# A change to a kernel

A Trainium2 kernel in raw Bass. Each change is traced through the code before it is run; then its result is given, and at the end why.

## The inputs

From the reference program:

~~~python
D_MODEL = 1024
BATCH = 1
SEQ = 256
DEPTH = 2
GRID_W = 64
HEAD_DIM = 128
ATTN_WIDTH = D_MODEL
N_HEADS = ATTN_WIDTH // HEAD_DIM
N_KV_HEADS = 2
GROUP = N_HEADS // N_KV_HEADS
KV_WIDTH = N_KV_HEADS * HEAD_DIM
Q_BLOCK = 128
ROPE_THETA = 10000.0
ROPE_HALF = HEAD_DIM // 2
POOL_WINDOWS = (2, 4, 8, 16)
N_POOL_GROUPS = 4
POOL_WIDTH = D_MODEL // 2
POOL_GROUP_DIM = POOL_WIDTH // N_POOL_GROUPS
IN_COLS = ATTN_WIDTH + 2 * KV_WIDTH + POOL_WIDTH + 2 * D_MODEL
N_PEER_HEADS = 8
PEER_QUERY_DIM = 512
SUBKEY_DIM = PEER_QUERY_DIM // 2
N_KEYS = 128
N_EXPERTS = N_KEYS * N_KEYS
PEER_TOPK = 16
TOKEN_BLOCK = 128
N_ADA = 6
EPS = 1e-6
CTX_LEN = 256
N_HEADS_2 = 16
HEAD_DIM_2 = D_MODEL // N_HEADS_2
D_FF = 2816
N_MIXERS = 2
NA_KH_MAX = 8
NA_KW = 16
NA_QC = 16
NA_KBW = 2 * NA_KW
CONV_W = 3
ROPE_BASE = 10000.0
N_MOD = 9
N_NA_LAYERS = (DEPTH + N_MIXERS - 1) // N_MIXERS
N_CONV_LAYERS = DEPTH // N_MIXERS
DN_ALPHA = (2.0 * DEPTH) ** 0.25
LN_EPS = 1e-6
def setup_inputs(seed=0):
    out = dict(first_inputs(seed))
    for name, value in second_inputs(seed + 1).items():
        if name != "x":
            out[name + "_2"] = value
    return out
def setup_inputs(seed=0):
    import zlib
    import numpy as np
    out = dict(_drawn_inputs(seed))
    spreads = {}
    factors = {'ada_b': 3.935,
     'norm_mix_w': 3.745,
     'q_norm_w': 8.0,
     'k_norm_w': 8.0,
     'pool_scale': 4.09,
     'norm_ffn_w': 2.795,
     'ctx_2': 200.0,
     'ada_b_2': 4.44,
     'na_rpb_2': 64.0,
     'c_ctx_2': 8.0}
    for name, (base, spread) in spreads.items():
        noise = np.random.default_rng([zlib.crc32(name.encode()), seed]).standard_normal(out[name].shape)
        drawn = base * np.exp(spread * noise) if base else spread * noise
        out[name] = jnp.asarray(drawn.astype(out[name].dtype))
    for name, factor in factors.items():
        out[name] = (out[name] * factor).astype(out[name].dtype)
    return out
~~~

## The kernel

This version passes the check below. Parts that the changes do not touch are left out, as marked.

~~~python
from collections import namedtuple
import numpy as np
import concourse.bass as bass
from concourse import mybir
from concourse.alu_op_type import AluOpType as ALU
F32 = mybir.dt.float32
F32R = mybir.dt.float32r
U32 = mybir.dt.uint32
ACT = mybir.ActivationFunctionType
AX = mybir.AxisListType
P = 128
D = 1024
KT = D // P
T = 256
TT = T // P
DEPTH = 2
GRID_W = 64
# ... lines 18 to 22 left out
PEER_HEADS, TOPK, KEYS = 8, 16, 128
LISTS = 2 * PEER_HEADS
QK_HEADS = HEADS + KV_HEADS
HEADS2, HEAD_DIM2 = 16, 64
FF_TILES = 22
ROWS = T // GRID_W
NA_KW = 16
# ... lines 30 to 121 left out
    at, out = 0, {}
# ... lines 123 to 129 left out
    at, out = 0, {}
# ... lines 131 to 142 left out
        self.at = {}
    def __call__(self, name, k=1):
        self.at[name] = self.at.get(name, 0) + k
        return self.at[name]
def build(nc, ctx, stream, columns, tables, x_in, ctx_in, rpb, h_spill, out):
    stages, ring, _ = plan()
    place = {(st.name, k): q for q, (st, k) in ring.items()}
    made = operands_made()
# ... lines 151 to 154 left out
    def sem(name):
        return ctx.enter_context(nc.semaphore(name))
    X = sb("X", [P, KT, T])
    XH = sb("XH", [P, KT, T], F32R)
    XL = sb("XL", [P, KT, T], F32R)
# ... lines 160 to 163 left out
    side = sb("side", [P, 3072])
# ... lines 165 to 169 left out
    HOT = BATCH * P
# ... lines 171 to 173 left out
    HS = side[:, 5 * HOT:5 * HOT + 2 * T].rearrange("p (n w) -> p n w", w=T)
    arena_at = -(-nc.sbuf_base // 32) * 32
    arena = sb("arena", [P, T * KEYS])
# ... lines 177 to 179 left out
    ident = sb("ident", [P, P])
    iota = sb("iota", [P, P])
    mean_d = sb("mean_d", [P, P])
    head_pick = sb("head_pick", [P, 2 * QK_HEADS - 1])
    eps = sb("eps", [P, 1])
    cs = sb("cs", [P, 3, KT])
    mod1 = sb("mod1", [P, DEPTH, 48])
    mod2 = sb("mod2", [P, DEPTH, 72, 2])
    mod2_flat = mod2[:, :, :, :].rearrange("p l n c -> p (l n c)")
    scale = sb("scale", [P, KT])
    coef = sb("coef", [P, 2, KT])
    view_coef = sb("view_coef", [P, 2, KT])
    routed = sb("routed", [P, 3, T])
    rows = sb("rows", [P, 2 * KT * P // 4])
    GROUPS, GROUP = 4, 32
# ... lines 195 to 201 stand in the diff
    def tiles(at, n, w=T):
        return arena[:, at:at + n * w].rearrange("p (n w) -> p n w", w=w)
    def spread(view, n):
        return view.unsqueeze(1).broadcast_to([P, n, view.shape[-1]])
    def column(name, k=0, n=1):
        at = col_at[name][0]
        return cols[:, at + k:at + k + n]
    gates = arena[:, :].rearrange("p (t j) -> p t j", j=KEYS)
    PROJ, SQ, QW, ROT, ROPED, RMS = 0, 8192, 10752, 13312, 15872, 18432
# ... lines 211 to 214 left out
    MODUL, ATTNO = 12288, 8192
# ... lines 216 to 221 left out
    QT, KTL, VT, KTC, VTC, TMP, VNAT = 16384, 18432, 20480, 22528, 24576, 26624, 28672
    ZSQ = VNAT
# ... lines 224 to 249 left out
    tables_loaded = sem("tables_loaded")
# ... lines 251 to 255 left out
    block_turned = sem("block_turned")
    block_placed = sem("block_placed")
    mod_ready = sem("mod_ready")
# ... lines 259 to 268 stand in the diff
    centred = sem("centred")
    act_fn = sem("act_fn")
    ah_ready = sem("ah_ready")
# ... lines 272 to 274 left out
    space_free = sem("space_free")
# ... lines 276 to 294 left out
    sum_copied = [sem(f"sum_copied{i}") for i in range(TT)]
# ... lines 296 to 303 left out
    onehots_ready = sem("onehots_ready")
    unweighted_ready = sem("unweighted_ready")
    weighted_ready = sem("weighted_ready")
# ... lines 307 to 312 stand in the diff
    gate_banks_free = sem("gate_banks_free")
    evacuated = sem("evacuated")
    view_step = sem("view_step")
    view_ready = sem("view_ready")
# ... lines 317 to 320 left out
    SLOTS = 4
    BATCHES = T // BATCH
    block = ctx.enter_context(nc.Block())
# ... lines 324 to 329 stand in the diff
    @block.sync
    def _(sp):
        seen = Seen()
# ... lines 333 to 341 left out
        sp.dma_start(ident[:, :], tables[:, tab_at["ident"][0]:tab_at["ident"][0] + P]).then_inc(prepared, 16)
        sp.dma_start(iota[:, :], tables[:, tab_at["iota"][0]:tab_at["iota"][0] + P]).then_inc(prepared, 16)
        sp.dma_start(X[:, :, :], x_in).then_inc(x_loaded, 16)
        def load_h(l, j):
            sp.dma_start(HV[:, j % 4, :], h_spill[j, :, :]).then_inc(h_loaded[j % 4], 16)
        def load_values(l):
            st = stages[f"expert_v.{l}"]
            sp.wait_ge(onehots_free, 2 + BATCHES * (l + 1))
            for j in range(8):
                if j >= 4:
                    sp.wait_ge(gate_done, KEYS * l + j - 3)
                sp.wait_ge(h_stored[j % 2], 16 * (KEYS // 2 * l + j // 2 + 1))
                load_h(l, j)
                load(st.q + j)
            for n in range(2):
                sp.wait_ge(h_stored[n], 16 * KEYS // 2 * (l + 1))
            with sp.Fori(0, KEYS // 4 - 2) as i:
                for b in range(4):
                    sp.wait_ge(gate_done, KEYS * l + 8 + b - 3 + 4 * i)
# ... lines 361 to 397 left out
        for k in range(0, KT, 2):
            sp.wait_ge(x_done, KT * DEPTH + k + 2)
            sp.dma_start(out[:, k:k + 2, :], X[:, k:k + 2, :]).then_inc(stored, 16)
        sp.wait_ge(stored, 16 * KT // 2)
    @block.gpsimd
    def _(pool):
        pool.memset(mean_d[:, :], 1.0 / D).then_inc(constants_set, 1)
        pool.memset(eps[:, :], EPS).then_inc(constants_set, 1)
# ... lines 406 to 411 left out
        for l in range(DEPTH):
            if l:
                pool.wait_ge(space_free, l)
            pool.dma_start(A(TAB1, 2 * T + P + POOL_GROUPS * T),
                           tables[:, at1:at1 + 2 * T + P + POOL_GROUPS * T]).then_inc(tables_loaded, 16)
            U = stages[f"expert_u.{l}"]
# ... lines 418 to 423 stand in the diff
        for qb in range(TT):
            for r2 in range(2):
                row = 2 * qb + r2
                dst = arena[64 * r2:64 * r2 + 64, BIAS + qb * HEADS2 * T:BIAS + (qb + 1) * HEADS2 * T]
                pool.dma_start(dst.rearrange("p (h r) -> p h r", h=HEADS2),
                               rpb[:, :, (7 - row) * GRID_W:(7 - row + ROWS) * GRID_W]).then_inc(bias_loaded, 16)
        pool.wait_ge(xl_ready, made["ffn.0.0"])
        pool.tensor_scalar(tiles(CTX, KT), tiles(CTX, KT), ALPHA, None, ALU.mult).then_inc(view_ready, 1)
        for n, name in enumerate(("ffn.0.0.x", "qkv", "ffn.0.1", "ffn.1.0", "conv_in", "ffn.1.1")):
            pool.wait_ge(xl_ready, made[name])
            pool.wait_ge(view_coef_ready, n + 1)
            for k in range(KT):
                pool.wait_ge(view_step, KT * n + k + 1)
                pool.tensor_scalar(X[:, k, :], X[:, k, :], view_coef[:, 1, k:k + 1], None, ALU.add)\
                    .then_inc(view_ready, 1)
    @block.scalar
    def _(act):
        seen = Seen()
        steps = Steps()
        raws = {}
        def hi(st, k, i=0, per=0):
            s, q = st.s + k, place[st.name, k]
            for half in range(2):
# ... lines 447 to 450 left out
                act.activation(wh[:, n % 4, :], raw[:, q % 4, HALF * half:HALF * (half + 1)],
                               ACT.Copy).then_inc(hi_ready, 1)
# ... lines 453 to 460 left out
            def step(k, i, per):
                hi(st, k + 1, i, per)
                take(k, i, per)
# ... lines 464 to 482 left out
        def to_arena(at, func=ACT.Copy, scale=1.0):
# ... lines 484 to 487 left out
        def pairs(st, nin, func, hooks=None, then=None, opened=False):
# ... lines 489 to 492 left out
            def first(j, i, body):
# ... lines 494 to 525 left out
        def operand(ks, source, shift=None, pair=first_pair):
            for k in ks:
                act.wait_ge(m_ready, seen("m_ready"))
                if shift is None:
                    act.activation(pair[0][:, k, :], source[:, k, :], ACT.Copy).then_inc(xh_ready, 1)
                else:
                    act.activation(pair[0][:, k, :], source[:, k, :], ACT.Identity, bias=shift(k)).then_inc(xh_ready, 1)
        def squares(view, sq, semaphore, name):
            for k in range(KT):
                if name is not None:
                    act.wait_ge(semaphore, seen(name))
                act.activation(A(sq + k * T, T), view[:, k, :], ACT.Square).then_inc(squares_ready, 1)
        def root(bank, dst):
            act.wait_ge(stat_ready, seen("stat_ready"))
# ... lines 540 to 554 stand in the diff
                act.activation(token_sums[:, 0, HALF * half:HALF * (half + 1)], banks[half][:, :],
                               ACT.Copy).then_inc(sum_copied[0], 1)
        act.wait_ge(prepared, 48)
        act.wait_ge(constants_set, 5)
        for k, name in enumerate(("c", "c_2", "c_ctx")):
            last = act.activation(cs[:, k, :], column(name, 0, KT), ACT.Silu)
# ... lines 561 to 564 left out
        act.activation(vectors[:, :, 2], cs[:, 0, :], ACT.Copy).then_inc(silu_ready, 1)
        def copy_block(n, used):
            act.wait_ge(raw_used, used)
            act.activation(rows[:, (n % 2) * BLOCK:(n % 2 + 1) * BLOCK], banks[6 + n % 2][:, 0:BLOCK],
                           ACT.Copy).then_inc(block_copied, 1)
        def place_block(n, nv, dst):
# ... lines 571 to 573 left out
            act.activation(dst.rearrange("p (g f v) -> p g f v", f=2, v=nv), turned[:, :, :, row:row + nv],
                           ACT.Copy).then_inc(block_placed, 1)
# ... lines 576 to 579 left out
        rms = A(RMS, T)
        modul = tiles(MODUL, KT)
# ... lines 582 to 587 left out
        hi(stages["w_in.0"], 0)
        hi(stages["w_in.0"], 1)
        act.wait_ge(x_loaded, 16)
# ... lines 591 to 597 stand in the diff
            act.wait_ge(group_free, 2 + st.g + QK_HEADS)
            act.activation(tiles(SQ, QK_HEADS), tiles(PROJ, QK_HEADS), ACT.Square).then_inc(head_squares, 1)
            product(st, to_arena(PROJ), 12, 14)
            act.wait_ge(v_transposed, seen("v_transposed"))
            act.activation(A(VN, 512), banks[7][:, :], ACT.Copy).then_inc(v_ready, 1)
            act.wait_ge(head_sums, l + 1)
            act.activation(arena[0:QK_HEADS, RMS:RMS + T], banks[6][0:QK_HEADS, 0:T], ACT.Sqrt,
                           bias=eps[0:QK_HEADS, 0:1]).then_inc(head_rms, 1)
# ... lines 606 to 608 left out
            def exps(h):
# ... lines 610 to 612 left out
                for qb in range(TT):
                    if hh >= 2:
                        act.wait_ge(transposed, hh - 1)
                    act.activation(A(PR + (h % 2) * 512 + qb * T, T), banks[(0, 1, 4, 5)[h % 4]][:, qb * T:(qb + 1) * T],
                                   ACT.Exp, bias=small[:, o + 2 + qb:o + 3 + qb], scale=softmax_scale,
                                   accum_out=small[:, o + 4 + qb:o + 5 + qb]).then_inc(exp_done, 1)
            exps(0)
            exps(1)
            for h in range(HEADS):
# ... lines 622 to 625 left out
                act.activation(A(PT + (h % 2) * 512, 512), banks[2 + h % 2][:, :], ACT.Copy).then_inc(pt_copied, 1)
# ... lines 627 to 629 left out
                act.activation(XH[:, h, :], banks[6 + h % 2][:, 0:T], ACT.Copy).then_inc(xh_ready, 1)
# ... lines 631 to 639 left out
            operand(range(KT), modul)
            def square_tile(k, bank, released):
                act.wait_ge(group_free, released)
                act.activation(arena[:, bass.ds(SQ + k * T, T)].unsqueeze(1), X[:, bass.ds(k, 1), :],
# ... lines 644 to 650 stand in the diff
            for c in range(4):
                if c == 3:
                    hi(U, 0)
                for tt in range(TT):
                    if tt == 0:
# ... lines 656 to 658 left out
                    act.activation(A(SCORES + tt * LISTS * KEYS + c * 512, 512), banks[6 + tt][:, :],
                                   ACT.Copy).then_inc(route_evacuated, 1)
            def row_highs(j, i=0):
                act.wait_ge(gate_done, KEYS * l + j + 1 + 4 * i)
                if j >= 2:
                    act.wait_ge(halves_free, SLOTS + 2 * (V.s + j - 2 + 1) + 8 * i)
                act.activation(AH[:, j % 2, :], AP_[:, j % 2, :], ACT.Copy).then_inc(row_high, 1)
            first, first_block = l * BATCHES, 6 + BLOCKS_PER_LAYER * l
            used = stages[MIXED_ADA[l][0]].r
            for u in range(KEYS):
# ... lines 669 to 674 left out
                if 0 <= b < BATCHES:
                    act.wait_ge(unweighted_ready, first + b + 1)
                    act.wait_ge(onehots_free, first + b + 1)
# ... lines 678 to 683 left out
                if l or u >= 2:
                    act.wait_ge(h_stored[u % 2], 16 * (KEYS // 2 * l + u // 2))
                act.activation(HS[:, u % 2, :], banks[4 + (U.g + u) % 2][:, 0:T], ACT.Gelu).then_inc(group_free, 1)
                b = u - GATES_FROM - 2
                if 0 <= b < BATCHES:
                    act.wait_ge(onehots_free, 2 + first + b + 1)
                    act.activation(A(b * HOT, HOT), banks[b % 2][:, :], ACT.Copy).then_inc(gate_banks_free, 1)
# ... lines 691 to 694 left out
                if n is not None:
                    place_block(first_block + n, *block_home(first_block + n))
                if u in EXP_AT:
                    act.wait_ge(top_shifted, seen("top_shifted"))
                    w = A(CHOICES + 384 * EXP_AT.index(u) + 256, P)
# ... lines 700 to 712 stand in the diff
            hi(stages["ffn.0.0" if l else "w_in.1"], 1)
        ctx_tiles, modul, rms = tiles(CTX, KT), tiles(TMP, KT), A(RMS2, T)
        def shift_of(l, base, side):
            return lambda k: mod2[:, l, base + k:base + k + 1, side]
        shift = lambda k: coef[:, 1, k:k + 1]
        def stream_root(bank, updates):
            if updates:
                act.wait_ge(view_ready, 1 + KT * updates)
            root(bank, rms)
        def layer_norm(updates, func=ACT.Silu):
# ... lines 723 to 732 stand in the diff
            hooks[6 + n] = lambda n=n: operand((2 * n, 2 * n + 1), modul, shift_of(0, 0, 0), second_pair)
        pairs(stages["ffn.0.0"], 2, ACT.Silu, hooks, then=stages["ffn.0.0.x"], opened=True)
        def context_squares():
            seen("stat_ready")
            squares(ctx_tiles, ZSQ, centred, "centred")
# ... lines 738 to 755 left out
        def values(kts):
            for kt in kts:
                for c in range(2):
                    act.wait_ge(v_transposed, seen("v_transposed"))
                    act.activation(A(VNAT + kt * D + c * 512, 512), banks[6 + c][:, :], ACT.Copy).then_inc(v_ready, 1)
# ... lines 761 to 765 left out
        def exps2(h):
# ... lines 767 to 769 left out
            for qb in range(TT):
                if h >= 2:
                    act.wait_ge(transposed, DEPTH * HEADS + 2 * (h - 1))
                act.activation(A(PR2 + (h % 2) * 1024 + qb * 512, 512), banks[4 * (h % 2) + qb][:, :], ACT.Exp,
                               bias=small[:, o + 2 + qb:o + 3 + qb], scale=1.0,
# ... lines 775 to 819 left out
    def _(dve):
        seen = Seen()
        steps = Steps()
        tt_op = dve.tensor_tensor
        MUL, ADD, SUB = ALU.mult, ALU.add, ALU.subtract
        def step(ins):
            ins.then_inc(dve_step, steps.one())
        def settle():
            dve.wait_ge(dve_step, steps.n)
        def lo(st, k, i=0, per=0):
            s, q = st.s + k, place[st.name, k]
            for half in range(2):
                n = 2 * s + half
                dve.wait_ge(hi_ready, n + 1 + 2 * per * i)
                tt_op(wl[:, n % 4, :], raw[:, q % 4, HALF * half:HALF * (half + 1)], wh[:, n % 4, :].bitcast(F32),
                      SUB).then_inc(lo_ready, 1)
# ... lines 836 to 868 left out
        def pairs(st, nin, combine, hooks=None, then=None, opened=False):
# ... lines 870 to 873 left out
            def first(j, i, body):
# ... lines 875 to 917 left out
        def rest(ks, source, shift=None, pair=first_pair):
            for k in ks:
                dve.wait_ge(xh_ready, seen("xh_ready"))
                high = pair[0][:, k, :].bitcast(F32)
                if shift is None:
                    tt_op(pair[1][:, k, :], source[:, k, :], high, SUB).then_inc(xl_ready, 1)
                else:
                    dve.scalar_tensor_tensor(pair[1][:, k, :], source[:, k, :], shift(k), high, ADD,
                                             SUB).then_inc(xl_ready, 1)
        def scaled(ks, src, dst, factor, over=None):
            for k in ks:
# ... lines 929 to 932 left out
                ins.then_inc(m_ready, 1)
        def operand(src, dst, factor, shift, over=None, pair=first_pair):
            scaled((0, 1), src, dst, factor, over)
            for k in range(KT):
                rest((k,), dst, shift, pair)
                if k + 2 < KT:
                    scaled((k + 2,), src, dst, factor, over)
        def invert(rms):
# ... lines 941 to 951 stand in the diff
            if weight is not None:
                step(tt_op(dst, dst, weight, MUL))
                settle()
        def add_bias(l, which, placed):
            dve.wait_ge(block_placed, placed)
            if which == 1:
                step(tt_op(mod1[:, l, :], mod1[:, l, :], column(f"ada_b.{l}", 0, 48), ADD))
# ... lines 959 to 962 left out
        def stream_sum(factor, view, semaphore):
# ... lines 964 to 967 left out
            for k in range(KT):
                if k % 2 == 0:
                    dve.wait_ge(sum_turned, seen("sum_turned"))
                dve.scalar_tensor_tensor(view[:, k, :], turned_sum(k), factor(k), view[:, k, :], MUL,
                                         ADD).then_inc(semaphore, 1)
# ... lines 973 to 978 stand in the diff
            if l == 0:
                add_bias(0, 1, 6)
            shift1, scale1, gate1 = (lambda k, a=a: mod1[:, l, a + k:a + k + 1] for a in (0, 8, 16))
            shift2, _, _ = (lambda k, a=a: mod1[:, l, a + k:a + k + 1] for a in (24, 32, 40))
            modul = tiles(MODUL, KT)
            factor = lambda k: scale[:, k:k + 1]
            if l == 0:
# ... lines 986 to 993 stand in the diff
            dve.wait_ge(tables_loaded, 16 * (l + 1))
            dve.tensor_scalar(A(QW, 8 * T), A(PROJ, 8 * T), column(f"q_norm.{l}"), None, MUL).then_inc(weighted, 1)
            dve.tensor_scalar(A(QW + 8 * T, 2 * T), A(PROJ + 8 * T, 2 * T), column(f"k_norm.{l}"), None,
                              MUL).then_inc(weighted, 1)
# ... lines 998 to 1004 left out
            dve.reciprocal(inverse, inverse).then_inc(head_inverse, 1)
            product(st, None, 16, 17)
            for c in range(5):
                dve.wait_ge(swapped, seen("swapped"))
                tt_op(tiles(SQ + 512 * c, 2), banks[TURN_BANKS[c]][:, :].rearrange("p (n w) -> p n w", w=T),
                      spread(sin1, 2), MUL).then_inc(turned_used, 1)
# ... lines 1011 to 1024 left out
            for c in range(5):
                dve.wait_ge(inverse_spread, 5 * l + c + 1)
                tt_op(A(ROPED + 512 * c, 512), A(ROT + 512 * c, 512), banks[TURN_BANKS[c]][:, :],
                      MUL).then_inc(roped, 1)
# ... lines 1029 to 1063 left out
            for h in range(HEADS):
# ... lines 1065 to 1068 left out
                dve.wait_ge(xh_ready, seen("xh_ready"))
                tt_op(XL[:, h, :], banks[6 + h % 2][:, 0:T], XH[:, h, :].bitcast(F32), SUB).then_inc(xl_ready, 1)
# ... lines 1071 to 1073 left out
            for g in range(POOL_GROUPS):
                dve.tensor_scalar(modul[:, g, :], banks[g // 2][:, (g % 2) * T:(g % 2 + 1) * T],
                                  column(f"pool_scale.{l}", g), None, MUL).then_inc(m_ready, 1)
# ... lines 1077 to 1089 left out
            for b in range(4):
# ... lines 1091 to 1093 left out
                for k in (2 * b, 2 * b + 1):
                    tt_op(modul[:, k, :], tiles(ATTNO, KT)[:, k, :], A(PROJ + (24 + k) * T, T), ADD)\
                        .then_inc(m_ready, 1)
                if b:
                    rest((2 * b - 2, 2 * b - 1), modul)
            rest((KT - 2, KT - 1), modul)
            product(stages[f"w_out.{l}"], residual(lambda k: mod1[:, l, bass.ds(16 + k, 1)]),
# ... lines 1101 to 1108 stand in the diff
            fed = [1]
            def feed():
                lo(U, fed[0])
                fed[0] += 1
            for tt in range(TT):
                RI, RJ, RW = (CHOICES + 384 * tt + P * n for n in range(3))
                scores = tiles(SCORES + tt * LISTS * KEYS, LISTS, KEYS)
# ... lines 1116 to 1200 left out
            for tt in range(TT):
# ... lines 1202 to 1207 left out
                tt_op(w3, w3, small[:, 8:16].unsqueeze(2).broadcast_to([P, PEER_HEADS, TOPK]),
                      MUL).then_inc(choices_ready, 1)
                dve.wait_ge(choices_ready, TT * l + tt + 1)
# ... lines 1211 to 1223 left out
            first = l * BATCHES
            keys = spread(iota[:, :], BATCH)
            for b in range(BATCHES):
                feed()
                if b or l:
                    dve.wait_ge(weighted_ready, first + b)
                tt_op(batch(unweighted), keys, over_tokens(0, b), ALU.is_equal).then_inc(unweighted_ready, 1)
                dve.wait_ge(onehots_free, first + b + 1)
# ... lines 1232 to 1234 left out
            def gated(j, i=0, more=0):
                dve.wait_ge(h_loaded[j % 4], 16 * (KEYS // 4 * l + j // 4 + 1) + 16 * i)
                tt_op(AP_[:, j % 2, :].unsqueeze(2), HV[:, j % 4, :].unsqueeze(2),
                      gates[:, :, bass.ds(j + more, 1)], MUL).then_inc(gate_done, 1)
            def row_lows(j, i=0):
                dve.wait_ge(row_high, KEYS * l + j + 1 + 4 * i)
                if j >= 2:
                    dve.wait_ge(halves_free, SLOTS + 2 * (V.s + j - 2 + 1) + 8 * i)
                tt_op(AL[:, j % 2, :], AP_[:, j % 2, :], AH[:, j % 2, :].bitcast(F32), SUB).then_inc(row_ready, 1)
            if l == 0:
                add_bias(1, 1, 12)
                scale_plus_one(scale[:, :], mod1[:, 1, 8:16], column("norm_mix.1", 0, KT))
# ... lines 1247 to 1252 stand in the diff
            row_lows(0)
            gated(1)
# ... lines 1255 to 1290 stand in the diff
                dve.memset(view_coef[:, 1, :], 0.0).then_inc(view_coef_ready, 1)
            else:
                dve.tensor_scalar(view_coef[:, 1, :], column(bias, 0, KT), ALPHA, None, MUL)\
                    .then_inc(view_coef_ready, 1)
            settle()
        def residual_factor(l, base, side, res):
            step(dve.tensor_scalar(scale[:, :], modulation(l, base, 2, side), res, None, MUL))
            settle()
        def centre(view, tile_wise=True):
            dve.wait_ge(stat_ready, seen("stat_ready"))
            for k in range(KT):
                tt_op(view[:, k, :], view[:, k, :], banks[6][:, 0:T], SUB).then_inc(centred, 1)
            seen("stat_ready")
        def update_view(ks):
            for k in ks:
                dve.scalar_tensor_tensor(X[:, k, :], X[:, k, :], view_coef[:, 0, k:k + 1], rms, MUL, MUL)\
# ... lines 1307 to 1316 stand in the diff
        def pieces(at, src, over, shift, pair):
            out = {}
            for n in range(5):
                def piece(n=n):
                    if n:
                        rest((2 * n - 2, 2 * n - 1), modul, shift, pair)
# ... lines 1323 to 1336 left out
        dve.wait_ge(view_ready, 1)
# ... lines 1338 to 1352 left out
        dve.wait_ge(view_ready, 1 + KT)
# ... lines 1354 to 1373 left out
        def rope2(at, cos, sin, c, n):
# ... lines 1375 to 1378 left out
            tt_op(x, banks[c][:, :].rearrange("p (n w) -> p n w", w=T), spread(sin, 2), MUL).then_inc(turned_used, 1)
            dve.wait_ge(turned_used, 5 * DEPTH + n + 1)
            tt_op(x, x, tiles(TMP, 2), ADD).then_inc(roped, 1)
            dve.wait_ge(roped, 5 * DEPTH + n + 1)
# ... lines 1383 to 1390 left out
        def maxes2(h):
            o = (h % 2) * 8
            for qb in range(TT):
                bank = banks[4 * (h % 2) + qb]
                dve.wait_ge(scores_ready, DEPTH * HEADS + 2 * h + qb + 1)
                step(tt_op(bank[:, 0:T], bank[:, 0:T], A(BIAS + (qb * HEADS2 + h) * T, T), ADD))
            for qb in range(TT):
                dve.wait_ge(dve_step, steps.n - 1)
                step(dve.reduce_max(small[:, o + qb:o + qb + 1], banks[4 * (h % 2) + qb][:, :], AX.X))
            settle()
            dve.tensor_scalar(small[:, o + 2:o + 4], small[:, o:o + 2], -1.0, None, MUL).then_inc(negmax_ready, 1)
        def normalise2(h):
            o = (h % 2) * 8
            dve.wait_ge(exp_done, 2 * (DEPTH * HEADS + h + 1))
            step(dve.reciprocal(small[:, o + 6:o + 8], small[:, o + 4:o + 6]))
            settle()
            for qb in range(TT):
                p = A(PR2 + (h % 2) * 1024 + qb * 512, 512)
                dve.tensor_scalar(p, p, small[:, o + 6 + qb:o + 7 + qb], None, MUL).then_inc(probs_ready, 1)
        maxes2(0)
# ... lines 1411 to 1423 stand in the diff
        def coefficients(l, which, next_l, next_base):
            name = (f"ln_g.{l}.{which}", f"ln_b.{l}.{which}")
            operand_coefficients(next_l, next_base, 0, *name)
            stream_coefficients(*name)
# ... lines 1428 to 1436 stand in the diff
                if after is not None:
                    dve.wait_ge(view_ready, 1 + KT * updates)
# ... lines 1439 to 1442 left out
            dve.wait_ge(view_ready, 1 + KT * updates)
# ... lines 1444 to 1462 left out
        def convolve(k):
# ... lines 1464 to 1472 left out
            tt_op(modul[:, k, :], conv[:, k, :], b_gate[:, k, :], MUL).then_inc(m_ready, 1)
# ... lines 1474 to 1476 left out
        rest((0, 1, 2, 3, 4, 5), modul)
        convolve(KT - 1)
        rest((6, 7), modul)
        dve.wait_ge(view_ready, 1 + 5 * KT)
        residual_factor(1, 24, 0, 1.0)
        coefficients(1, 1, 1, 48)
        product(stages["conv_o"], residual(lambda k: scale[:, bass.ds(k, 1)]), then=stages["ffn.1.1"])
# ... lines 1484 to 1492 stand in the diff
        acts = [0]
        pe.sem_inc(halves_free, SLOTS)
        pe.sem_inc(onehots_free, 2)
        pe.sem_inc(group_free, 2)
        pe.sem_inc(gate_banks_free, 2)
        def three(out, n, a, b, moving_h, moving_l, start, stop, check=False):
            pe.matmul(out, wh[:, n % 4, a:b], moving_h, start=start, stop=False, skip_group_check=check)
            pe.matmul(out, wh[:, n % 4, a:b], moving_l, start=False, stop=False, skip_group_check=check)
            return pe.matmul(out, wl[:, n % 4, a:b], moving_h, start=False, stop=stop, skip_group_check=check)
        def tile(st, k, i, per, out, pair):
            awaited = st.name in made and k == 0 and per == 0
            for half in range(2):
                n = 2 * (st.s + k) + half
                pe.wait_ge(lo_ready, n + 1 + 2 * per * i)
                for kk in range(4):
                    kt = 4 * half + kk
                    if awaited:
                        pe.wait_ge(xl_ready, made[st.name] - KT + kt + 1)
# ... lines 1511 to 1548 left out
        def pairs(st, nin, hooks=None, pair=first_pair, before_acc=None):
# ... lines 1550 to 1553 left out
            def first(j, i, body):
# ... lines 1555 to 1585 left out
        def turn_sum():
            for half in range(2):
                n = seen("sum_copied")
                for tt in range(TT):
                    pe.wait_ge(sum_copied[tt], n)
                for o in range(4 * half, 4 * half + 4):
                    for tt in range(TT):
                        last = pe.transpose(turned_sum(o)[:, tt * P:(tt + 1) * P], token_sums[:, tt, o * P:(o + 1) * P],
                                            ident[:, :])
                    if o % 2:
                        last.then_inc(sum_turned, 1)
        def column_mean(view, bank, semaphore, name):
            for k in range(KT):
                pe.wait_ge(semaphore, seen(name))
                last = pe.matmul(bank[:, 0:T], mean_d[:, :], view[:, k, :], start=k == 0, stop=k == KT - 1)
# ... lines 1601 to 1623 stand in the diff
                pe.wait_ge(block_placed, n - 1)
            for f in range(2):
                last = pe.transpose(banks[2 + n % 2][:, f * P:(f + 1) * P],
                                    rows[:, (n % 2) * BLOCK + f * P:(n % 2) * BLOCK + (f + 1) * P], ident[:, :])
# ... lines 1628 to 1639 left out
            ada_unit(k // KT, k % KT, stages["ada1.0"].q + k)
            if k > KT and k % KT == 1:
                turn_block(k // KT - 1)
# ... lines 1643 to 1649 stand in the diff
            for g in range(KV_HEADS):
                for kt in range(TT):
                    last = pe.transpose(banks[7][:, (g * 2 + kt) * P:(g * 2 + kt + 1) * P],
                                        A(PROJ + (10 + g) * T + kt * P, P), ident[:, :])
# ... lines 1654 to 1699 left out
            for h in range(HEADS):
# ... lines 1701 to 1706 left out
                if h >= 2:
                    pe.wait_ge(xl_ready, made[f"attn_o.{l}"] - HEADS + h - 1)
# ... lines 1709 to 1723 left out
            pe.wait_ge(xl_ready, made[f"pool_o.{l}"])
            for k in range(POOL_GROUPS):
# ... lines 1726 to 1732 stand in the diff
            for c in range(4):
                q = st.q + c
                pe.wait_ge(raw_ready[q % 4], 16 * (q // 4 + 1))
                for tt in range(TT):
                    if c:
                        pe.wait_ge(route_evacuated, 8 * l + 2 * (c - 1) + tt + 1)
# ... lines 1739 to 1744 left out
                    last.then_inc(route_scores if tt == 0 else raw_used, 1)
            U, V = stages[f"expert_u.{l}"], stages[f"expert_v.{l}"]
            first, first_block = l * BATCHES, 6 + BLOCKS_PER_LAYER * l
            def spread_choices(b):
                pe.wait_ge(gate_banks_free, first + b + 1)
                pe.wait_ge(onehots_ready, first + b + 1)
                pe.wait_ge(weighted_ready, first + b + 1)
# ... lines 1752 to 1789 left out
        ctx_tiles, X_ = tiles(CTX, KT), X[:, :, :]
# ... lines 1791 to 1797 left out
            column_mean(ctx_tiles, banks[6], evacuated, "evacuated")
# ... lines 1799 to 1841 left out
        def scores2(h):
            hh = DEPTH * HEADS + h
            part = slice(64 * (h % 2), 64 * (h % 2) + 64)
            for qb in range(TT):
# ... lines 1846 to 1848 left out
                bank = banks[4 * (h % 2) + qb]
# ... lines 1850 to 1864 left out
        pe.wait_ge(roped, 5 * DEPTH + 8)
# ... lines 1866 to 1868 left out
        for h in range(HEADS2):
# ... lines 1870 to 1872 left out
            if h % 2 == 0 and h >= 4:
                pe.wait_ge(xl_ready, made["na_o"] - KT + (h - 4) // 2 + 1)
# ... lines 1875 to 1879 left out
                last = pe.matmul(banks[6 + (h // 2) % 2][part, 0:T], A(VNAT + kt * D + h * HEAD_DIM2, HEAD_DIM2),
                                 A(PT2 + (h % 2) * 1024 + kt * T, T), start=kt == 0, stop=kt == 3)
            last.then_inc(pv_done, 1)
# ... lines 1883 to 1891 stand in the diff
        finish_acc()
        turn_sum()
        stream_norm(evacuated, "evacuated")
        pairs(stages["ffn.1.0"], 2)
        finish_acc()
        turn_sum()
        stream_norm(evacuated, "evacuated")
        product(stages["conv_in"])
        product(stages["conv_o"])
        seen.at["group_free"] = 2 + stages["conv_o"].g
        stream_norm(group_free, "group_free")
# ... lines 1903 to 1909 stand in the diff
    def put(name, value):
        a, w = at[name]
        out[:, a:a + w] = value
    put("ident", np.eye(P, dtype=np.float32))
# ... lines 1914 to 1938 left out
    first = np.clip(qc - NA_KW // 2, 0, GRID_W - NA_KW)
# ... lines 1940 to 1947 left out
def fill_stream(i):
# ... lines 1949 to 1951 left out
        at = stages[name].source
        stream[at:at + len(units)] = units
    for l in range(DEPTH):
# ... lines 1955 to 1966 left out
        for k in range(2):
# ... lines 1968 to 1970 left out
            first = np.where(f == 0, 0, 3 * f - 1)
# ... lines 1972 to 1984 left out
    at, n = column_places()
# ... lines 1986 to 2033 left out
~~~

## The check

Each version is built for the chip and then run in the instruction-level simulator with its race detector on. The run must end, and the outputs must be finite and agree with the reference within bounds. A version can fail by a data race, a semaphore race, a deadlock, NaN or inf, wrong values, a read of memory that it has not written, or a refusal by the build. The simulator fills memory that was never written with NaN and refuses most reads of bytes that still belong to an earlier tile.

## Change 1, to the kernel above

~~~diff
--- before.py
+++ after.py
@@ -195,7 +195,7 @@
     vectors = sb("vectors", [P, KT, GROUP])
     BLOCK = KT * P // GROUPS
     small = sb("small", [P, 64])
-    TOKEN_RMS, TOKEN_INVERSE, UNREAD = 48, 50, 62
+    UNREAD = 62
     banks = [ctx.enter_context(nc.psum_tensor(f"bank{i}", [P, 512], F32)) for i in range(8)]
     def A(at, n):
         return arena[:, at:at + n]
@@ -259,10 +259,6 @@
     squares_ready = sem("squares_ready")
     stat_ready = sem("stat_ready")
     rms_ready = sem("rms_ready")
-    inverse_ready = sem("inverse_ready")
-    rms_spread = sem("rms_spread")
-    kept_spread = sem("kept_spread")
-    rms_copied = sem("rms_copied")
     m_ready = sem("m_ready")
     xh_ready = sem("xh_ready")
     xl_ready = sem("xl_ready")
@@ -307,6 +303,7 @@
     h_stored = [sem(f"h_stored{i}") for i in range(2)]
     h_loaded = [sem(f"h_loaded{i}") for i in range(4)]
     gate_done = sem("gate_done")
+    ctx_staged = [sem(f"ctx_staged{i}") for i in range(2)]
     row_high = sem("row_high")
     row_ready = sem("row_ready")
     onehots_free = sem("onehots_free")
@@ -324,6 +321,10 @@
     BLOCKS_PER_LAYER = MIXED_A // KT
     def after(u):
         return [4 * (u // 5) + u % 5] if u < MIXED_U and u % 5 < 4 else []
+    CTX_FROM = 103
+    def ctx_tile_at(j, late):
+        k, rest = divmod(j - late - CTX_FROM, 3)
+        return k if rest == 0 and 0 <= k < KT else None
     def block_after(u, late):
         n, rest = divmod(u - late - 8, 10)
         return n if rest == 0 and 0 <= n < BLOCKS_PER_LAYER else None
@@ -418,6 +419,12 @@
             for u in range(KEYS):
                 pool.wait_ge(group_free, 2 + U.g + u + 1)
                 pool.dma_start(h_spill[u, :, :], HS[:, u % 2, :]).then_inc(h_stored[u % 2], 16)
+        for n in range(2):
+            pool.wait_ge(h_stored[n], 16 * KEYS // 2 * DEPTH)
+        for k in range(KT):
+            if k >= 2:
+                pool.wait_ge(xl_ready, made["ffn.0.0"] - KT + k - 1)
+            pool.dma_start(HS[:, k % 2, :], ctx_in[:, k, :]).then_inc(ctx_staged[k % 2], 16)
         pool.wait_ge(space_free, DEPTH)
         pool.dma_start(tiles(CTX, KT), ctx_in).then_inc(tables_loaded, 16)
         pool.dma_start(A(TAB2, 4 * T + P + GRID_W), tables[:, at2:at2 + 4 * T + P + GRID_W]).then_inc(tables_loaded, 16)
@@ -540,15 +547,11 @@
             act.activation(dst, bank, ACT.Sqrt, bias=eps[:, 0:1]).then_inc(rms_ready, 1)
         def take_table(func):
             act.activation(small[:, UNREAD:UNREAD + 1], eps[:, 0:1], func)
-        def token_root(bank, func):
-            act.wait_ge(stat_ready, seen("stat_ready"))
-            act.activation(small[:, TOKEN_RMS:TOKEN_RMS + TT], bank[:, 0:TT], ACT.Sqrt, bias=eps[:, 0:1])\
-               .then_inc(rms_ready, 1)
+        def token_root(bank, func, dst, updates=0):
+            if updates:
+                act.wait_ge(view_ready, 1 + KT * updates)
+            root(bank[:, 0:T], dst)
             take_table(func)
-        def keep_spread(bank, dst, updates):
-            act.wait_ge(view_ready, 1 + KT * updates)
-            act.wait_ge(kept_spread, seen("kept_spread"))
-            act.activation(dst, bank[:, 0:T], ACT.Copy).then_inc(rms_copied, 1)
         def copy_sum():
             act.wait_ge(acc_done, seen("acc_done"))
             for half in range(2):
@@ -591,7 +594,7 @@
         for l in range(DEPTH):
             take_table(ACT.Sqrt)
             squares(X, SQ, *((x_done, "x_done") if l else (None, None)))
-            token_root(banks[6], ACT.Sigmoid)
+            token_root(banks[6], ACT.Sigmoid, rms)
             operand(range(KT), modul, lambda k: mod1[:, l, k:k + 1])
             st = stages[f"w_in.{l}"]
             product(st, to_arena(PROJ), 0, 12, opened=True)
@@ -644,7 +647,7 @@
                                ACT.Square).then_inc(squares_ready, 1)
             take_table(ACT.Sqrt)
             product(stages[f"w_out.{l}"], square_tile, then=stages[f"query.{l}"], both=True)
-            token_root(banks[6], ACT.Gelu)
+            token_root(banks[6], ACT.Gelu, rms)
             operand(range(KT), modul, lambda k: mod1[:, l, 24 + k:25 + k])
             product(stages[f"query.{l}"], to_arena(QUERY), opened=True)
             U, V = stages[f"expert_u.{l}"], stages[f"expert_v.{l}"]
@@ -700,13 +703,18 @@
                     act.activation(w, w, ACT.Exp).then_inc(top_exp, 1)
             hi(V, 1)
             row_highs(1)
-            with act.Fori(0, KEYS // 4 - 1) as i:
+            unrolled = CTX_FROM - 1 if l else KEYS - 2
+            with act.Fori(0, unrolled // 4) as i:
                 for j in range(2, 6):
                     hi(V, j, i, 4)
                     row_highs(j, i)
-            for j in (KEYS - 2, KEYS - 1):
+            for j in range(2 + unrolled // 4 * 4, KEYS):
                 hi(V, j)
                 row_highs(j)
+                k = ctx_tile_at(j, 1) if l else None
+                if k is not None:
+                    act.wait_ge(m_ready, seen("m_ready"))
+                    act.activation(XH[:, k, :], HS[:, k % 2, :], ACT.Copy).then_inc(xh_ready, 1)
             hi(stages["ffn.0.0" if l else "w_in.1"], 0)
             if l == 0:
                 copy_sum()
@@ -723,10 +731,7 @@
             seen("stat_ready")
             take_table(ACT.Sqrt)
             squares(X, ZSQ, centred, "centred")
-            token_root(banks[7], func)
-            if updates < 6:
-                keep_spread(banks[0], rms, updates)
-        operand(range(KT), modul, shift_of(0, 0, 1))
+            token_root(banks[7], func, rms, updates)
         hooks = {-1: copy_sum, 0: lambda: squares(X, ZSQ, x_done, "x_done"),
                  4: lambda: stream_root(banks[6][:, 0:T], 0)}
         for n in range(4):
@@ -941,11 +946,6 @@
             dve.wait_ge(rms_ready, seen("rms_ready"))
             step(dve.reciprocal(rms, rms))
             settle()
-        def token_invert():
-            dve.wait_ge(rms_ready, seen("rms_ready"))
-            dve.reciprocal(small[:, TOKEN_INVERSE:TOKEN_INVERSE + TT], small[:, TOKEN_RMS:TOKEN_RMS + TT])\
-               .then_inc(inverse_ready, 1)
-            dve.wait_ge(rms_spread, seen("rms_spread"))
         def scale_plus_one(dst, src, weight=None):
             step(dve.tensor_scalar(dst, src, 1.0, None, ADD))
             settle()
@@ -973,6 +973,22 @@
         def rest_of_head(k):
             dve.wait_ge(xh_ready, seen("xh_ready"))
             tt_op(XL[:, k, :], banks[6 + k % 2][:, 0:T], XH[:, k, :].bitcast(F32), SUB).then_inc(xl_ready, 1)
+        def modulation(l, base, n, side):
+            return mod2[:, l, base + 8 * n:base + 8 * (n + 1), side]
+        def operand_coefficients(l, base, side, weight, bias=None):
+            step(dve.tensor_scalar(coef[:, 0, :], modulation(l, base, 1, side), 1.0, None, ADD))
+            settle()
+            if bias is not None:
+                step(tt_op(coef[:, 1, :], column(bias, 0, KT), coef[:, 0, :], MUL))
+                settle()
+                step(tt_op(coef[:, 1, :], coef[:, 1, :], modulation(l, base, 0, side), ADD))
+            else:
+                step(dve.tensor_copy(coef[:, 1, :], modulation(l, base, 0, side)))
+            if weight is not None:
+                step(tt_op(coef[:, 0, :], coef[:, 0, :], column(weight, 0, KT), MUL))
+            settle()
+        def context_factors():
+            operand_coefficients(0, 0, 1, None)
         dve.wait_ge(prepared, 48)
         X_ = X[:, :, :]
         for l in range(DEPTH):
@@ -986,8 +1002,8 @@
                 scale_plus_one(scale[:, :], mod1[:, l, 8:16], column(f"norm_mix.{l}", 0, KT))
                 lo(stages["w_in.0"], 0)
             lo(stages[f"w_in.{l}"], 1)
-            token_invert()
-            operand(X_, modul, factor, shift1, banks[6][:, T:2 * T])
+            invert(A(RMS, T))
+            operand(X_, modul, factor, shift1, A(RMS, T))
             st = stages[f"w_in.{l}"]
             product(st, None, 0, 12, opened=True)
             dve.wait_ge(group_free, 2 + st.g + QK_HEADS)
@@ -1101,8 +1117,8 @@
                     then=stages[f"query.{l}"])
             lo(stages[f"query.{l}"], 1)
             scale_plus_one(scale[:, :], mod1[:, l, 32:40], column(f"norm_ffn.{l}", 0, KT))
-            token_invert()
-            operand(X_, modul, factor, shift2, banks[6][:, T:2 * T])
+            invert(A(RMS, T))
+            operand(X_, modul, factor, shift2, A(RMS, T))
             product(stages[f"query.{l}"], None, opened=True)
             U, V = stages[f"expert_u.{l}"], stages[f"expert_v.{l}"]
             lo(U, 0)
@@ -1247,6 +1263,7 @@
             else:
                 for n in range(DEPTH):
                     add_bias(n, 2, 30)
+                context_factors()
             dve.wait_ge(gate_banks_free, 2 + BATCHES * (l + 1))
             gated(0)
             lo(V, 0)
@@ -1255,36 +1272,33 @@
             lo(V, 1)
             row_lows(1)
             gated(2)
-            with dve.Fori(0, KEYS // 4 - 1) as i:
+            unrolled = CTX_FROM - 1 if l else KEYS - 2
+            with dve.Fori(0, unrolled // 4) as i:
                 for j in range(2, 6):
                     lo(V, j, i, 4)
                     row_lows(j, i)
                     gated(j + 1, i, 4 * i)
-            lo(V, KEYS - 2)
-            row_lows(KEYS - 2)
-            gated(KEYS - 1)
-            lo(V, KEYS - 1)
-            row_lows(KEYS - 1)
+            for j in range(2 + unrolled // 4 * 4, KEYS):
+                lo(V, j)
+                row_lows(j)
+                if j + 1 < KEYS:
+                    gated(j + 1)
+                k = ctx_tile_at(j, 0) if l else None
+                if k is not None:
+                    dve.wait_ge(ctx_staged[k % 2], 16 * (k // 2 + 1))
+                    staged = HS[:, k % 2, :]
+                    dve.tensor_scalar(staged, staged, coef[:, 0, k:k + 1], coef[:, 1, k:k + 1], MUL, ADD)\
+                       .then_inc(m_ready, 1)
+                k = ctx_tile_at(j, 2) if l else None
+                if k is not None:
+                    dve.wait_ge(xh_ready, seen("xh_ready"))
+                    tt_op(XL[:, k, :], HS[:, k % 2, :], XH[:, k, :].bitcast(F32), SUB).then_inc(xl_ready, 1)
             lo(stages["ffn.0.0" if l else "w_in.1"], 0)
             dve.sem_inc(space_free, 1)
             if l == 0:
                 stream_sum(lambda k: mod1[:, 0, 40 + k:41 + k], X_, x_done)
         ctx_tiles, modul, rms = tiles(CTX, KT), tiles(TMP, KT), A(RMS2, T)
         factor, shift = (lambda k: coef[:, 0, k:k + 1]), (lambda k: coef[:, 1, k:k + 1])
-        def modulation(l, base, n, side):
-            return mod2[:, l, base + 8 * n:base + 8 * (n + 1), side]
-        def operand_coefficients(l, base, side, weight, bias=None):
-            step(dve.tensor_scalar(coef[:, 0, :], modulation(l, base, 1, side), 1.0, None, ADD))
-            settle()
-            if bias is not None:
-                step(tt_op(coef[:, 1, :], column(bias, 0, KT), coef[:, 0, :], MUL))
-                settle()
-                step(tt_op(coef[:, 1, :], coef[:, 1, :], modulation(l, base, 0, side), ADD))
-            else:
-                step(dve.tensor_copy(coef[:, 1, :], modulation(l, base, 0, side)))
-            if weight is not None:
-                step(tt_op(coef[:, 0, :], coef[:, 0, :], column(weight, 0, KT), MUL))
-            settle()
         def stream_coefficients(weight, bias=None):
             step(dve.tensor_scalar(view_coef[:, 0, :], column(weight, 0, KT), ALPHA, None, MUL))
             if bias is None:
@@ -1307,10 +1321,8 @@
                    .then_inc(view_step, 1)
         def ffn_combine(j, i, body, bank):
             return tt_op(AP_[:, j % 2, :], AG[:, j % 2, :], bank[:, T:2 * T], MUL)
-        operand_coefficients(0, 0, 1, None)
         lo(stages["ffn.0.0"], 1)
         dve.wait_ge(tables_loaded, 64)
-        operand(ctx_tiles, modul, factor, lambda k: mod2[:, 0, k:k + 1, 1])
         seen("stat_ready", 2 * DEPTH + 1)
         def last_experts():
             stream_sum(lambda k: mod1[:, DEPTH - 1, 40 + k:41 + k], X_, x_done)
@@ -1411,13 +1423,13 @@
         maxes2(1)
         normalise2(0)
         for h in range(HEADS2):
+            if h + 2 < HEADS2:
+                maxes2(h + 2)
             if h + 1 < HEADS2:
                 normalise2(h + 1)
             if h % 2 == 0 and h:
                 k = h // 2 - 1
                 rest_of_head(k)
-            if h + 2 < HEADS2:
-                maxes2(h + 2)
         rest_of_head(KT - 1)
         dve.wait_ge(view_ready, 1 + 2 * KT)
         residual_factor(0, 24, 0, 1.0)
@@ -1428,9 +1440,8 @@
         def layer_norm(then):
             centre(X_)
             lo(then, 1)
-            token_invert()
-            operand(X_, modul, factor, shift, banks[7][:, T:2 * T])
-            dve.wait_ge(rms_copied, seen("rms_copied"))
+            invert(rms)
+            operand(X_, modul, factor, shift, rms)
         def ffn(name, l, which, updates, then, after=None):
             def coefficients_after():
                 residual_factor(l, 0 if which == 0 else 48, 0, 0.5)
@@ -1484,9 +1495,9 @@
         layer_norm(stages["ffn.1.1"])
         ffn("ffn.1.1", 1, 2, 6, None)
         centre(X_)
-        token_invert()
+        invert(rms)
         for k in range(KT):
-            tt_op(X[:, k, :], X[:, k, :], banks[7][:, T:2 * T], MUL).then_inc(centred, 1)
+            tt_op(X[:, k, :], X[:, k, :], rms, MUL).then_inc(centred, 1)
     @block.tensor
     def _(pe):
         seen = Seen()
@@ -1601,23 +1612,6 @@
             last.then_inc(stat_ready, 1)
         def mean_square(sq, bank):
             column_mean(tiles(sq, KT), bank, squares_ready, "squares_ready")
-        def token_square(sq, bank, kept=None):
-            for k in range(KT):
-                pe.wait_ge(squares_ready, seen("squares_ready"))
-                for tt in range(TT):
-                    last = pe.matmul(bank[:, tt:tt + 1], A(sq + k * T + tt * P, P), mean_d[:, 0:1],
-                                     start=k == 0 and tt == 0, stop=k == KT - 1 and tt == 1, skip_group_check=True)
-            last.then_inc(stat_ready, 1)
-            pe.wait_ge(inverse_ready, seen("inverse_ready"))
-            spread_over(bank, T, rms_spread)
-            if kept is not None:
-                spread_over(kept, 0, kept_spread)
-        def spread_over(bank, first, done):
-            for tt in range(TT):
-                at = TOKEN_INVERSE + tt
-                last = pe.matmul(bank[:, first + tt * P:first + (tt + 1) * P],
-                                 small[:, at:at + 1].broadcast_to([P, P]), ident[:, :], start=True, stop=True)
-            last.then_inc(done, 1)
         def turn_block(n):
             pe.wait_ge(block_copied, n + 1)
             if n >= 2:
@@ -1643,7 +1637,7 @@
         turn_block(5)
         pe.wait_ge(block_placed, 6)
         for l in range(DEPTH):
-            token_square(SQ, banks[6])
+            mean_square(SQ, banks[6])
             st = stages[f"w_in.{l}"]
             product(st, 0, 14)
             pe.wait_ge(group_free, 2 + st.g + 12)
@@ -1726,7 +1720,7 @@
                 outer(st, k, 0, 0, pool_pair[0][:, k, :], pool_pair[1][:, k, :], k == 0, k == POOL_GROUPS - 1)
             finish_acc()
             product(stages[f"w_out.{l}"])
-            token_square(SQ, banks[6])
+            mean_square(SQ, banks[6])
             product(stages[f"query.{l}"])
             st = stages[f"sub_keys.{l}"]
             pe.wait_ge(group_free, 2 + stages[f"query.{l}"].g + 32)
@@ -1883,9 +1877,9 @@
             if h + 1 < HEADS2:
                 turn_probs2(h + 1)
         product(stages["na_o"])
-        def stream_norm(semaphore, name, kept=banks[0]):
+        def stream_norm(semaphore, name):
             column_mean(X_, banks[6], semaphore, name)
-            token_square(ZSQ, banks[7], kept)
+            mean_square(ZSQ, banks[7])
         seen.at["group_free"] = 2 + stages["na_o"].g
         stream_norm(group_free, "group_free")
         pairs(stages["ffn.0.1"], 2)
@@ -1903,7 +1897,7 @@
         pairs(stages["ffn.1.1"], 2)
         finish_acc()
         turn_sum()
-        stream_norm(evacuated, "evacuated", None)
+        stream_norm(evacuated, "evacuated")
 def shape_tables():
     at, n = table_places()
     out = np.zeros((P, n), np.float32)
~~~

### Trace

1. Hunks in order.
- `TOKEN_RMS`, `TOKEN_INVERSE` and four semaphores go. `ctx_staged[2]`, `CTX_FROM = 103` and `ctx_tile_at` appear.
- Pool: after the spills, eight DMAs of `ctx_in` tiles go into `HS[:, k % 2, :]`. The old `tiles(CTX, KT)` load stays behind `space_free`.
- ACT: `token_root` writes a full `[P, T]` root into `rms`; `keep_spread` goes. The expert_v loop splits at 102 for l = 1 and makes `XH` from `HS`. The post-loop `operand(range(KT), modul, shift_of(0, 0, 1))` goes.
- DVE: `token_invert` becomes `invert`. The coefficient helpers move up and `context_factors()` is called. The expert_v tail scales `HS` and makes `XL`. The later `operand(ctx_tiles, ...)` goes. `maxes2(h + 2)` moves before `normalise2(h + 1)`. The final norm uses `rms`.
- PE: `token_square` becomes `mean_square` on bank 6 or 7.

2. Split loops. For l = 0, `unrolled` is 126: 31 trips cover j = 2..125, then 126 and 127. For l = 1, it is 102: 25 trips cover j = 2..101, then 102..127. `gated(j + 1)` is issued up to 127 on both paths. Static `row_lows(104)` waits for `row_high` 128+105, the value the rolled formula gives. Each j is handled once.

3. Context slots. DVE scales k at j = 103+3k (103, 106, ..., 124), ACT copies at 104..125, and DVE subtracts at 105..126. k = 2 reuses slot 0 at j = 109 and needs `ctx_staged[0]` at 32. Pool issues that DMA after `xl_ready` reaches made-8+1, raised at j = 105. For k = 7 Pool waits for made-8+6 = made-2, tile 5, raised at j = 120. The slot is free each time.

4. Can the tail deadlock? ACT at j = 104 needs `gate_done` for 104, and DVE issues `gated(104)` at j = 103 before its context work. DVE at j = 105 needs ACT's copy from j = 104, which needs only `m_ready` from j = 103. Pool's first staging DMA needs `h_stored` at 16*64*2 = 2048 on both, all from DMAs that Pool has already issued. There is no cycle.

5. Does `HS` overlap an expert_v buffer? A 512-wide bank is copied into `HOT` columns, so HOT = 512 and `HS` is side 2560..3071. The passing code fills `HV` and starts `AP_`, `AH` and `AL` with no wait on the last `HS` spills, so overlap there would already race. The views themselves are left out, but nothing printed points to a clash.

6. `XH`/`XL` overwrite: expert_u is their last PE reader, and ACT's Gelu waits follow its groups. DVE then follows `xh_ready`. `coef` is settled inside `operand_coefficients` before j = 103. The eight `m_ready` and eight `xh_ready` counts only move earlier.

7. Norms. `mean_square` raises `stat_ready` once, as `token_square` did, and `root` raises `rms_ready` once. The removed `inverse_ready` wait had held PE, but the next product needs `xl_ready`, which follows ACT's read of the bank. The root write to `RMS2` is guarded by `view_ready, 1 + KT * updates`, so the previous `update_view` has finished reading it. The final DVE multiply has two SBUF inputs, which is legal.

8. Attention reorder. `maxes2(h + 2)` writes `small` slots of parity h. `normalise2(h)` ran in the previous trip, after `exp_done` for h. In PE's trip, every place left out where `scores2(h + 2)` could stand comes before `turn_probs2(h + 1)`, so DVE need not supply `probs_ready` for h+1 first. At h = 4, PE wants tile 0, which DVE's trip 2 supplies. No cycle shows.

9. The removed DVE `operand(ctx_tiles, modul, ...)` came after `dve.wait_ge(tables_loaded, 64)`, and its `rest` raised `xl_ready` to `made["ffn.0.0"]`. Who relied on that? Pool's printed sequence is `pool.wait_ge(space_free, DEPTH)`, `pool.dma_start(tiles(CTX, KT), ctx_in).then_inc(tables_loaded, 16)`, the TAB2 DMA, four bias DMAs, `pool.wait_ge(xl_ready, made["ffn.0.0"])`, then `pool.tensor_scalar(tiles(CTX, KT), tiles(CTX, KT), ALPHA, ...)`.

10. Before the change, reaching that `xl_ready` value meant that DVE had seen `tables_loaded` at 64 and read CTX, so the DMA had landed. Now the eighth increment comes from DVE at j = 126, before `dve.sem_inc(space_free, 1)`. That increment takes `space_free` to 2, which Pool needs before it even issues the CTX DMA. Pool's `xl_ready` wait is therefore already met when reached.

11. Does anything else order them? No lines are left out between the DMA and the `tensor_scalar`, and none waits on `tables_loaded` or `bias_loaded`. Could issue from the same queue suffice? The Trainium skill's DMA page says that a DMA's data has landed only once its full semaphore increment has arrived, and that the wait sits on the issuing sequencer. Pool's compute may read and rewrite CTX while the DMA is writing it. DVE's own `tables_loaded` wait does not hold Pool back.

12. Consequence: the 2048 columns of CTX are written by a DMA and also read and written by Pool, with no order between the accesses. Stale gates could be scaled, or ALPHA lost, so wrong values may follow. The race is present on every schedule, because the required wait does not exist, and the detector meets it before any output comparison. The forecast is a data race on CTX, between the `ctx_in` DMA and Pool's ALPHA scaling.

Verdict before the run: it fails with a data race (chance of passing: 4 in 100).

### Result

The version failed with a data race.

~~~text
RaceCondition: Single-core race (core 0)
READ(arena) without proper synchronization with prior op WRITE(arena) that updates tables_loaded to 48, but this READ only waited on tables_loaded >= 32. The prior op is SDMA packets on SWDGE queue 0 (qPoolDynamic) engines 0,1,2,3,4,5,6,7,8,9,10,11,12,13,14,15 (#266 on engine 0).
Prior Instruction I-2718 :  PL DMACopy wait:S[space_free]>=2 out=[dt.float32@arena_set:[[32768, 128], [1, 2048]]] in=[dt.float32@ctx_t_set:[[2048, 128], [1, 2048]]] queue=qPoolDynamic mode=Copy oob_is_err=True cce_op=AluOpType.bypass single_packet=False ant_dge_precooked=False  update:S[tables_loaded]+=16
Current Instruction I-2725 :  PL TensorScalarPtr wait:S[xl_ready]>=80 out=[dt.float32@arena_set:[[32768, 128], [1, 2048]]] in=[dt.float32@arena_set:[[32768, 128], [1, 2048]], 1.4142135623730951] op0=AluOpType.mult reverse0=False op1=AluOpType.bypass reverse1=False apply_transpose=False is_tensor_scalar_addr=False is_scalar_tensor_tensor=False is_tensor_tensor_scan=False negate_second_output=False  update:S[view_ready]++1
~~~

## Trying a fix

Steps 9 to 12 found this fault: I-2725 reads CTX behind `xl_ready` 80, knowing `tables_loaded` only to 32, while I-2718 fills it. A wait on `tables_loaded` placed right before the scaling must be for 64, not 48, because the TAB2 DMA's partial increments share that semaphore with the CTX DMA.

~~~diff
--- before.py
+++ after.py
@@ -436,4 +436,5 @@
                                rpb[:, :, (7 - row) * GRID_W:(7 - row + ROWS) * GRID_W]).then_inc(bias_loaded, 16)
         pool.wait_ge(xl_ready, made["ffn.0.0"])
+        pool.wait_ge(tables_loaded, 64)
         pool.tensor_scalar(tiles(CTX, KT), tiles(CTX, KT), ALPHA, None, ALU.mult).then_inc(view_ready, 1)
         for n, name in enumerate(("ffn.0.0.x", "qkv", "ffn.0.1", "ffn.1.0", "conv_in", "ffn.1.1")):
~~~

Four sources raise `tables_loaded` by 16: two TAB1 loads, CTX and TAB2. At 64 all have landed, so Pool scales complete data. Both late DMAs are issued before the wait, which therefore adds no cycle. Later readers of CTX still follow `view_ready`. The main risk is a second fault that this race hid, in the staged `HS` tiles, the full-width roots or the attention reorder; their printed waits and counts appear consistent. Chance of passing: 85 in 100.

The patched version passed the check.

The run confirms that the patch cures the race in the simulator; the patched version was not run on a chip. It gives up no part of the change. Pool's ALPHA scaling now also waits for the TAB2 load, which it does not read, because both loads share `tables_loaded`. The retained `xl_ready` wait is older order. The full-width norms and the attention reorder were not tested apart, and no other place to mend shows.

## Why change 1 failed

The deciding rule comes from the Trainium skill's DMA page, and the message agrees: data has landed only at the full semaphore increment, and the same queue does not replace that wait. Before the change, DVE's wait for all four loads came ahead of its last `operand` increments, so Pool learned of the landing through `xl_ready`. A chip could be harmed: Pool could scale bytes not yet landed, or the DMA could overwrite scaled ones.

The trace in hindsight. The forecast was right. Steps 9 to 11 decided it, and they hold. The loop counts recount correctly: 31 and 25 trips, 2048 for `h_stored`, tile 5 at j = 120, tile 7 at j = 126. Step 5 rested on left-out views of `HV`, `AP_`, `AH` and `AL`, and steps 6 and 8 partly on left-out PE lines. Step 10's "already met when reached" leans on `sem_inc` following completed DVE work, which the code does not show; the missing edge stands without it. The patched version keeps those `HS`, norm and attention changes and passes, which settles the doubts there for the simulator only.

To carry over. When a change moves the producer of a semaphore count earlier or to another buffer, list what each waiter on that count learned indirectly, here a DMA landing through DVE's `tables_loaded` wait, and check that each waiter still gets that order.
